# A change to a kernel

A Trainium2 kernel in raw Bass for eight cores. Each change is traced through the code before it is run; then its result is given, and at the end why.

## The inputs

From the reference program:

~~~python
D_MODEL = 2048
BATCH = 4
SEQ = 2048
DEPTH = 1
DEC_BATCH = 128
DEC_SEQ = 1
RWKV_HEADS = 16
HEAD_SIZE = 64
RWKV_WIDTH = RWKV_HEADS * HEAD_SIZE
LORA_RANK = 64
LRU_WIDTH = 1024
LRU_BLOCKS = 16
LRU_BLOCK = LRU_WIDTH // LRU_BLOCKS
CONV_W = 4
LRU_C = 8.0
SHIFT_W = 3 * RWKV_WIDTH + 2 * LORA_RANK
IN_W = SHIFT_W + RWKV_WIDTH + 2 * LRU_WIDTH + 2 * D_MODEL
RMS_EPS = 1e-6
GN_EPS = 1e-5 * HEAD_SIZE
def setup_inputs(seed: int = 0) -> dict:
    key = jax.random.key(seed)
    ks = jax.random.split(key, 32)
    f32 = jnp.float32
    L = DEPTH
    def nrm(k, shape, scale):
        return jax.random.normal(k, shape, f32) * scale
    a_c = jax.random.uniform(ks[26], (L, LRU_WIDTH), f32, minval=0.9, maxval=0.999)
    a_base = a_c ** (1.0 / LRU_C)
    lru_lambda = jnp.log(a_base) - jnp.log1p(-a_base)
    return {
        "x_prompt": nrm(ks[0], (BATCH, SEQ, D_MODEL), 1.0),
        "x_sample": nrm(ks[1], (DEC_BATCH, DEC_SEQ, D_MODEL), 1.0),
        "state_shift": nrm(ks[2], (L, DEC_BATCH, SHIFT_W), 1.0),
        "state_wkv": nrm(ks[3], (L, DEC_BATCH, RWKV_HEADS, HEAD_SIZE, HEAD_SIZE), 0.3),
        "state_conv": nrm(ks[4], (L, DEC_BATCH, CONV_W - 1, LRU_WIDTH), 1.0),
        "state_lru": nrm(ks[5], (L, DEC_BATCH, LRU_WIDTH), 0.5),
        "norm_g": 1.0 + nrm(ks[6], (L, D_MODEL), 0.02),
        "w_in": nrm(ks[7], (L, D_MODEL, IN_W), D_MODEL ** -0.5),
        "rwkv_mu": jax.random.uniform(ks[8], (L, SHIFT_W), f32),
        "w_decay0": jax.random.uniform(ks[9], (L, RWKV_WIDTH), f32, minval=-5.0, maxval=-0.5),
        "w_decay_up": nrm(ks[10], (L, LORA_RANK, RWKV_WIDTH), 0.5 * LORA_RANK ** -0.5),
        "w_iclr0": nrm(ks[11], (L, RWKV_WIDTH), 0.3),
        "w_iclr_up": nrm(ks[12], (L, LORA_RANK, RWKV_WIDTH), LORA_RANK ** -0.5),
        "k_k": 0.85 + nrm(ks[13], (L, RWKV_WIDTH), 0.05),
        "k_a": 1.0 + nrm(ks[14], (L, RWKV_WIDTH), 0.05),
        "r_k": nrm(ks[15], (L, RWKV_HEADS, HEAD_SIZE), 0.1),
        "ln_x_g": 1.0 + nrm(ks[16], (L, RWKV_WIDTH), 0.02),
        "ln_x_b": nrm(ks[17], (L, RWKV_WIDTH), 0.02),
        "w_out_rwkv": nrm(ks[18], (L, RWKV_WIDTH, D_MODEL), RWKV_WIDTH ** -0.5),
        "conv_w": nrm(ks[19], (L, CONV_W, LRU_WIDTH), CONV_W ** -0.5),
        "conv_b": nrm(ks[20], (L, LRU_WIDTH), 0.02),
        "lru_gx_w": nrm(ks[21], (L, LRU_BLOCKS, LRU_BLOCK, LRU_BLOCK), LRU_BLOCK ** -0.5),
        "lru_gx_b": nrm(ks[22], (L, LRU_WIDTH), 0.02),
        "lru_ga_w": nrm(ks[23], (L, LRU_BLOCKS, LRU_BLOCK, LRU_BLOCK), LRU_BLOCK ** -0.5),
        "lru_ga_b": nrm(ks[24], (L, LRU_WIDTH), 0.02),
        "lru_lambda": lru_lambda,
        "w_out_lru": nrm(ks[25], (L, LRU_WIDTH, D_MODEL), LRU_WIDTH ** -0.5),
        "w_out": nrm(ks[27], (L, D_MODEL, D_MODEL), D_MODEL ** -0.5),
        "final_norm_g": 1.0 + nrm(ks[28], (D_MODEL,), 0.02),
    }
~~~

## The kernel

This version passes the check below. Parts that the changes do not touch are left out, as marked.

~~~python
import numpy as np
import concourse.bass as bass
import concourse.mybir as mybir
from concourse.bass_utils import run_bass_kernel_spmd
F32 = mybir.dt.float32
BF16 = mybir.dt.bfloat16
AF = mybir.ActivationFunctionType
ALU = mybir.AluOpType
AX = mybir.AxisListType
NCORES = 8
D = 2048
CW = 1024
INW = 10368
SHW = 3200
PT = 512
NS = 16
NCOL = PT + NS
NCH = 8
G0, MU0, WD0, WI0, KK0, KA0, RK0, LG0, LB0, CW0, CB0, GXB0, GAB0, LAM0, NPV = (
    0, 16, 41, 49, 57, 65, 73, 81, 89, 97, 129, 137, 145, 153, 161)
DSC = 0.6065306597126334
ROWS = [slice(0, 64), slice(64, 128)]
FULL = [False, False, True, True]
SAMP = [False, False, False, True]
RINGS = {"z": [0, 1], "m": [3, 4], "p": [2, 5, 6], "c": [7], "mz": [0, 1, 2], "my": [4, 5, 6], "ms": [3, 7]}
NW = 6
NWO = 11
TILES = [8, 0, 1, 2, 3, 4, 5, 6, 7]
def unit(n):
    return n // 16 * 2 + n % 2, n % 16 // 2
class Plan:
    def __init__(self):
        self.steps = []
        self.order = {"P": [], "A": [], "D": []}
        self.bank = {}
        self.fills = [0] * 8
        self.turn = dict.fromkeys(RINGS, 0)
        self.blocks = []
        self.block = {}
        self.last = []
        self.num = {}
        self.count = {}
    def fix(self, key, b):
        self.bank.setdefault(key, []).append((b, self.fills[b]))
        self.fills[b] += 1
    def take(self, key, name, n=1):
        for _ in range(n):
            self.fix(key, RINGS[name][self.turn[name] % len(RINGS[name])])
            self.turn[name] += 1
    def use(self, name, where, key):
        if name not in self.block:
            self.block[name] = len(self.blocks)
            self.blocks.append((name, where))
            self.last.append(key)
        self.last[self.block[name]] = key
    def weights(self, st):
        k, p = st[:2]
        if k in COLUMN and st[-1] == 0:
            self.use((k, p // 2) + st[2:-1], COLUMN[k] + (st[3] * 8 if k == "z" else 0) + st[2], st[:-1])
        elif k == "z24":
            self.use((k, p // 2), 24, st)
    def add(self, *st):
        k = st[0]
        self.num[st] = self.count[k] = self.count.get(k, -1) + 1
        if k in ("mz", "my"):
            self.take(st, k, 2)
            self.take(st, "ms")
            if k == "mz":
                self.use(st, 49 + st[2] * 16 + st[1], st)
        elif k == "ot":
            self.take(st, "ms")
        elif k == "fo":
            for cg in range(4):
                self.fix(st, self.num[st] % 2 * 4 + cg)
        self.steps.append(st)
        for x in self.order.values():
            x.append(st)
COLUMN = {"z": 0, "rg": 25, "lz": 33, "lg": 41}
WEIGHT = {"z": 2, "rg": 2, "lz": 2, "lg": 2, "h": 1.5, "g": 1.5, "y": 2, "kks": 2, "bos": 2, "pm": 3, "pv": 3, "lora": 1,
          "sb": 3}
LANES = {"xs": (1.0, 13.0), "z0": (-2.0, -1.64), "lora0": (-1.61, -1.561), "kk0": (-1.501, -1.154), "cl0": (-1.354, -1.305), "kkr0": (-1.305, -1.256), "av0": (-1.256, -1.158), "ex0": (-1.158, -1.06), "a0": (-1.0, -0.7), "t0": (-0.7, -0.288), "t40": (-0.288, -0.205), "t50": (-0.205, -0.164), "ta0": (-0.164, -0.081), "pp0": (-0.081, -0.04), "h0": (-0.2, 0.94), "lz0": (-0.23, 0.0), "lc0": (0.34, 0.39), "la0": (0.53, 0.585), "lh0": (0.585, 0.64), "z1": (-2.0, -1.67), "lora1": (-1.55, -1.512), "kk1": (-1.512, -1.399), "cl1": (-1.399, -1.362), "kkr1": (-1.362, -1.324), "av1": (-1.324, -1.248), "bo1": (-1.248, -1.105), "ex1": (-1.135, -1.06), "a1": (-1.03, -0.663), "t1": (-0.663, -0.297), "t41": (-0.297, -0.223), "t51": (-0.223, -0.187), "ta1": (-0.187, -0.113), "pp1": (-0.113, -0.077), "rt1": (-0.077, -0.04), "h1": (-0.2, 0.745), "y1": (0.745, 0.94), "sb1": (1.21, 1.535), "pm1": (1.535, 1.596), "rg1": (1.596, 1.758), "pv1": (1.758, 1.819), "pn1": (1.839, 1.88), "lg1": (0.6, 0.87), "lz1": (-0.23, 0.0), "lc1": (0.34, 0.45), "la1": (0.53, 0.585), "lh1": (0.585, 0.64), "lb0": (0.17, 0.17), "lb1": (0.17, 0.17)}
def lane(steps, name, n):
    first, last = LANES[name + str(unit(n)[0] // 2)]
    w = [0 if st[0] in ("sh", "rs", "lc", "lo") else WEIGHT.get(st[0], 1) for st in steps]
    out, done, mid = [], 0, first
    for st, v in zip(steps, w):
        mid = first + (last - first) * (done + v / 2) / max(sum(w), 1) if v else mid
        out.append((n + mid, st))
        done += v
    return out
def quarters(*key):
    return [key + (q,) for q in range(4)]
def unit_steps(n):
    p, hp = unit(n)
    full = FULL[p]
    gs = range(2) if full else range(1)
    z = []
    for g in range(3) if full else (1, 2):
        z += quarters("z", p, hp, g) + [("sh", p, hp, g)]
    a = [("am", p, hp, 1, g) for g in gs] + [("y1", p, hp)] + [("am", p, hp, 0, g) for g in gs] + [("qa", p, hp)]
    a += [("lx", p, hp, 0, 0), ("ly", p, hp, 0), ("tk", p, hp, 0), ("tk", p, hp, 1)]
    t = []
    for lev in range(1, 4):
        t += [("lx", p, hp, lev, 0), ("lx", p, hp, lev, 1), ("ly", p, hp, lev)]
        if lev == 1:
            t.append(("wv", p, hp))
    parts = {
        "z": z, "lora": [("lora", p, hp)], "kk": [("kk", p, hp), ("kks", p, hp)], "cl": [("cl", p, hp)],
        "kkr": [("kkr", p, hp)], "av": [("av", p, hp), ("km", p, hp)], "ex": [("ex", p, hp), ("b2", p, hp)], "a": a, "t": t,
        "t4": [("ly", p, hp, 4), ("lx", p, hp, 4, 0)], "t5": [("lx", p, hp, 5, 0)],
        "ta": [("ta", p, hp, 0), ("ta", p, hp, 1)], "pp": [("pp", p, hp)],
        "h": [("h0", p, hp), ("g", p, hp)] + [("h", p, hp, ch) for ch in range(NCH)],
        "lz": quarters("lz", p, hp) + [("lc", p, hp)], "lb": [("lb", p, hp)], "lc": [("lgate", p, hp)], "la": [("la", p, hp)], "lh": [("lh", p, hp)]}
    if full:
        parts.update({
            "bo": [("bo", p, hp), ("bos", p, hp)], "rt": [("rt", p, hp)], "y": [("y", p, hp), ("ye", p, hp)],
            "pm": [("pm", p, hp)], "rg": quarters("rg", p, hp) + [("rs", p, hp)], "pv": [("pv", p, hp)],
            "pn": [("pn", p, hp), ("po", p, hp)], "lg": quarters("lg", p, hp) + [("lo", p, hp)]})
    if SAMP[p]:
        parts["sb"] = [("sb", p, hp, i) for i in range(5)] + [("sy", p, hp)]
    out = []
    for name, steps in parts.items():
        out += lane(steps, name, n)
    return out
def xstage(p):
    return [("x", p, t) for t in range(4)] + [("xt", p, k) for k in range(16)]
class Work:
    def __init__(self, us, after, banks):
        self.us, self.after, self.banks = us, after, banks
        self.place = self.start = self.end = None
def worklist():
    w = {}
    def op(st, engine, us, *after, banks=()):
        w[st, engine] = Work(us, list(after), list(banks))
# ... lines 135 to 149 left out
        st = ("z24", p)
        last = [(st, "D")]
# ... lines 152 to 163 left out
        def of(k, *rest, back=0):
            return (k,) + (unit(n - back) if n >= back else ("-", n)) + rest
        def projection(k, g, done):
            for q in range(4):
                st = of(k, *g, q)
                banks = []
                if q == 0:
                    banks.append(("z", 1, 1, done[:1]))
                if q == 3 and (samp or k == "z" and g == (0,) and p == 2):
                    banks.append(("m", 1, 1, done[-1:]))
                op(st, "P", 0.9 + 0.6 * len(banks) * (q == 3), (of(k, *g, q - 1), "P"), (("z24", p), "P"), banks=banks)
        def pe(st, us, engine, us2, *after, ring="p", n=1, more=(), times=1):
            op(st, "P", us, *after, banks=[(ring, n, times, [(st, engine)])])
            op(st, engine, us2, (st, "P"), *more)
        done = [of("b2", back=1), "D"]
        done = tuple(done)
# ... lines 180 to 185 left out
        st = of("lora")
# ... lines 187 to 238 left out
        st = of("lc")
# ... lines 240 to 243 left out
        done = [(of("lgate"), "A")]
# ... lines 245 to 268 left out
            for i in range(5):
                st = of("sb", i)
                op(st, "G", 2, (of("b2"), "A") if i == 0 else (of("sb", i - 1), "P"), (("sb", 3, hp - 1, 4), "P"), (("xts", 3), "D"))
                op(st, "P", 0.6, (st, "G"), banks=[("p", 2, 1, [(st, "D")])])
                op(st, "D", 1.4 if i == 1 else 2.7, (st, "P"), (of("sb", i - 1), "D"), (("sy", 3, hp - 1), "S"))
            op(of("sy"), "S", 8, (of("sb", 4), "D"))
    return w
AHEAD, HOP = 0.3, 0.15
def planned():
    plan = Plan()
    z0 = LANES["z0"][0]
    rows = [(-9 + i / 32, st) for i, st in enumerate(xstage(0) + [("z24", 0), ("zl", 0)])]
    rows += [(z0 + i / 32, st) for i, st in enumerate(xstage(1) + [("z24", 1), ("zl", 1)] + [("st", i) for i in range(5)])]
    xs = xstage(2) + xstage(3) + [("x", 3, 4), ("xts", 3)]
    rows += [(LANES["xs"][0] + (LANES["xs"][1] - LANES["xs"][0]) * i / len(xs), st) for i, st in enumerate(xs)]
    rows += [(13.6, ("z24", 2)), (13.6, ("zl", 2)), (13.9, ("z24", 3)), (13.9, ("zl", 3))]
    for n in range(32):
        rows += unit_steps(n)
    work = worklist()
    waiting = {e: {} for e in "PADGS"}
    begun = {}
    for place, st in sorted(rows, key=lambda row: row[0]):
        plan.num[st] = plan.count[st[0]] = plan.count.get(st[0], -1) + 1
        begun[st] = None
        for e in "PADGS":
# ... lines 294 to 299 left out
        x.banks = [(ring, n, times, [work[e] for e in empty]) for ring, n, times, empty in x.banks]
    free = dict.fromkeys("PADGS", 0.0)
    held = {}
    def empty(ring, now):
        return [b for b in RINGS[ring] if all(e.end is not None and e.end + HOP <= now for e in held.get(b, ()))]
    now = 0.0
    while any(waiting.values()):
        front = min(q[0].place for kinds in waiting.values() for q in kinds.values())
        idle = True
        for e, kinds in waiting.items():
# ... lines 310 to 331 left out
            for ring, n, times, by in best.banks:
                own = empty(ring, now)[:n]
                for b in own:
                    held[b] = by
                taken[ring] = own, times
            if taken:
                key = st[:-1] if st[0] in COLUMN else ("g",) + st[1:3] if st[0] == "h" else st
                if len(taken) == 2 and st[0] == "lgate":
                    for b, c in zip(taken["p"][0], taken["m"][0]):
                        plan.fix(key, b)
                        plan.fix(key, c)
                else:
                    for own, times in taken.values():
# ... lines 345 to 353 left out
        if idle:
            now = min([x for x in list(free.values()) if x > now] + [a.end + HOP for a in work.values()
                                                                    if a.end is not None and a.end + HOP > now + 1e-9])
    plan.steps = sorted(begun, key=lambda st: (begun[st] is None, begun[st]))
    plan.add("fence")
    for j in range(16):
        for st in (("mz", j, 0), ("mz", j, 1), ("my", j, 0), ("my", j, 1)):
            plan.add(*st)
        if j:
            plan.add("ot", j - 1)
    for t in TILES:
        plan.add("fo", t)
    return plan
def build():
    nc = bass.Bass("TRN2", target_bir_lowering=False)
    plan = planned()
    pe, act, dve, pool, sp = nc.tensor, nc.scalar, nc.vector, nc.gpsimd, nc.sync
    def din(name, shape):
        return nc.dram_tensor(name, shape, F32, kind="ExternalInput").ap()
    def dout(name, shape):
        return nc.dram_tensor(name, shape, F32, kind="ExternalOutput").ap()
# ... lines 375 to 402 left out
    def sb(name, shape, dt):
        return nc.sbuf_tensor("s_" + name, shape, dt).__enter__()
    pb = [nc.psum_tensor("pb%d" % i, [128, 512], F32).__enter__() for i in range(8)]
# ... lines 406 to 423 left out
    GXW = sb("GXW", [128, 8, 64], BF16)
    GAW = sb("GAW", [128, 8, 64], BF16)
# ... lines 426 to 442 left out
    SA = sb("SA", [128, NS], F32)
    hlast = sb("hlast", [128, 16, 1], BF16)
    LW = sb("LW", [128, 2 * PT + NS], BF16)
    hTB = sb("hTB", [128, 16, 2 * PT + NS], BF16)
    HA = sb("HA", [128, 16, 2 * PT + NS], BF16)
    hTA = HA
    ORT, OGT = HA[:, 0:8, :], HA[:, 8:16, :]
    HT = [hTA, hTB]
    WB = [sb("WB%d" % i, [128, 16, 128], BF16) for i in range(NW)]
    AN = 25344
    ARENA = sb("ARENA", [128, AN], F32)
    at = [0]
    def carve(nbytes, dt=F32):
        o = at[0]
        at[0] += nbytes // 4
        assert at[0] <= AN, at[0]
        x = ARENA[:, o:o + nbytes // 4]
        return x if dt == F32 else x.bitcast(BF16)
    def blocks(nbytes, *shape):
        x = carve(nbytes, BF16)
        if len(shape) == 2:
            return x.rearrange("p (c l) -> p c l", l=shape[1])
        return x.rearrange("p (w c l) -> p w c l", c=shape[1], l=shape[2])
    xn = carve(4 * D * 2, BF16).rearrange("p (t d) -> p t d", t=4)
    XT0 = carve(D * 4)
    end = at[0]
    at[0] = 0
# ... lines 470 to 472 left out
    DG = carve(NS * 64 * 2, BF16)
    BONb = [carve(NCOL * 2, BF16) for _ in range(4)]
    RTP = [blocks(1024, NCH, 64) for _ in range(2)]
    assert at[0] <= end
    at[0] = end
    Rt, Kt, Vt, CL, AI, KM, T2, T1 = [carve(NCOL * 4) for _ in range(8)]
    RKV = [Rt, Kt, Vt]
    EPt = carve(NCH * 65 * 4).rearrange("p (c l) -> p c l", l=65)
    lru0 = at[0]
    XP, XC, GX, GA, E2t, SG = [carve(NCOL * 4) for _ in range(6)]
    XT1 = ARENA[:, lru0:lru0 + D]
    XS = carve(NS * 4)
    XCB = carve(NCOL * 2, BF16)
    ARP = [blocks(2048, NCH, 128) for _ in range(2)]
    KTP, BTP, VBP = [[blocks(1024, NCH, 64) for _ in range(2)] for _ in range(3)]
    states = at[0]
    TOKP = [blocks(3072, 3, NCH, 64) for _ in range(2)]
    AW = blocks(2048, 2, NCH, 64)
    MSKP = [blocks(2048, 2, NCH, 64) for _ in range(2)]
    MSBP = [blocks(2048, 2, NCH, 64) for _ in range(2)]
    XQ = [blocks(2048, 2, NCH, 64) for _ in range(2)]
    YL = [blocks(1024, NCH, 64) for _ in range(2)]
    TAUP = [blocks(2048, 2, NCH, 64) for _ in range(2)]
    PTP = [blocks(1024, NCH, 64) for _ in range(2)]
    HBP = [blocks((NCH + 1) * 128, NCH + 1, 64) for _ in range(2)]
    HD = [carve(64 * 4) for _ in range(2)]
    STIN = [ARENA[0:NS, states + o:states + o + w] for o, w in ((0, SHW), (SHW, 3072), (SHW + 3072, 1024))]
    at[0] = 0
    MT = carve(16 * (2 * PT + NS) * 2, BF16).rearrange("p (j c) -> p j c", j=16)
    WOB = [[blocks(2048, 8, 128) for _ in range(2)] for _ in range(2)]
    GT = [[carve(PT * 4) for _ in range(2)] + [carve(NS * 4)] for _ in range(2)]
    STG = [carve(PT * 4) for _ in range(2)]
    JUNK = [WOB[q // 2][q % 2].rearrange("p a b -> p (a b)").bitcast(F32) for q in range(4)]
    WOUT = [carve(D * 2, BF16) for _ in range(NWO)]
    hflat = hTB[:].rearrange("p a b -> p (a b)").bitcast(F32)
    OUTB = [hflat[:, i * D:(i + 1) * D] for i in range(3)]
    FG = hflat[:, 3 * D:4 * D]
    def pv(off, i):
        return pvec[:, off + i:off + i + 1]
    def c3(t):
        return t[:, 0:PT].rearrange("p (c l) -> p c l", l=64)
    sems = {}
    def s(name):
        if name not in sems:
            sems[name] = nc.alloc_semaphore(name=name)
        return sems[name]
    def room(key, i=0):
        b, u = plan.bank[key][i]
        return s("done%d" % b), u
    def fill(key, i=0):
        return s("full%d" % plan.bank[key][i][0])
    def filled(key, i=0):
        b, u = plan.bank[key][i]
        return s("full%d" % b), u + 1
    def empty(key, i=0):
        return s("done%d" % plan.bank[key][i][0])
    def emptied(key, i=0):
        b, u = plan.bank[key][i]
        return s("done%d" % b), u + 1
    def num(*st):
        return plan.num[st]
    def ps(key, i=0):
        return pb[plan.bank[key][i][0]]
    def nu(p, hp):
        return p // 2 * 16 + hp * 2 + p % 2
    def fu(p, hp):
        return nu(p, hp) - 16
    def before(p, hp, k):
        return unit(nu(p, hp) - k)
    def ocols(p):
        return slice(p % 2 * PT, p % 2 * PT + width(p))
    def parts(p):
        return [slice(0, PT), slice(PT, NCOL)] if SAMP[p] else [slice(0, PT)]
    def width(p):
        return NCOL if SAMP[p] else PT
    def plan_am(p, hp, x):
        return [("am", p, hp, x, g) for g in (range(2) if FULL[p] else range(1))]
    def wslot(k):
        return WB[k % NW]
    def cols(p):
        return slice(p % 2 * PT, p % 2 * PT + PT)
# ... lines 554 to 558 left out
        def load(k):
            if k >= NW:
                pool.wait_ge(*filled(plan.last[k - NW], -1))
            if k < len(plan.blocks):
                where = w_in[plan.blocks[k][1]]
            else:
                where = wout_d[NWO + k - len(plan.blocks)]
            pool.dma_start(out=wslot(k)[:].rearrange("p a b -> p (a b)"), in_=where).then_inc(s("wb%d" % (k % NW)), 16)
        def load_branches(j):
            for i in range(2):
                if j >= 2:
                    pool.wait_ge(*filled(("my", j - 2, i), -1))
                pool.dma_start(out=WOB[j % 2][i].rearrange("p a b -> p (a b)"), in_=(worw_d, wolru_d)[i][j]).then_inc(
                    s("ab%d%d" % (j % 2, i)), 16)
            if 2 <= j < 2 + NWO:
                pool.dma_start(out=WOUT[j - 2], in_=wout_d[j - 2]).then_inc(s("ld_wo"), 16)
# ... lines 575 to 596 left out
        after = {}
# ... lines 598 to 600 left out
        for st in plan.steps:
# ... lines 602 to 625 left out
    for st in plan.steps:
# ... lines 627 to 630 left out
    STP = [(0, 0, 16), (0, 16, 9), (1, 0, 16), (1, 16, 8), (2, 0, 8)]
    OT = [[(shcP[0][:], 25), (hcar[:], 8)], [(convc[:, q, :], 8) for q in range(3)]]
# ... lines 633 to 635 left out
    def ot_dst(i):
        if i < 11:
            g = (i - 4) * 512
            return o_shs[:, g:min(g + 512, SHW)]
        g = (i - 11) % 2 * 512
        return o_lrus[:, g:g + 512] if i < 13 else o_convs[:, 2, g:g + 512]
# ... lines 642 to 645 left out
    def out_load(i):
        t = TILES[i]
        if t < 8:
            sp.dma_start(out=OUTB[i % 3], in_=xrows[2 + t // 4][t % 4 * 128:(t % 4 + 1) * 128, :]).then_inc(
                s("ld_ob%d" % (i % 3)), 16)
        else:
            sp.dma_start(out=OUTB[i % 3][0:NS, :], in_=xs_d[:, :]).then_inc(s("ld_ob%d" % (i % 3)), 16)
    def program_sp():
        sp.dma_start(out=pvec[:], in_=pvec_d[:, :]).then_inc(s("ld_pvec"), 16)
        sp.dma_start(out=flag[:], in_=flag_d[:, :]).then_inc(s("ld_flag"), 16)
        for st in plan.steps:
# ... lines 657 to 709 left out
            elif k == "fo":
                i, t = num(*st), st[1]
                if i == 0:
                    sp.wait_ge(*filled(("mz", 15, 1), -1))
                    sp.dma_start(out=FG, in_=fng_d.partition_broadcast(128)).then_inc(s("ld_fg"), 16)
                    for ii in range(3):
# ... lines 716 to 734 left out
    def program_pe():
        def ready(name):
            kb = plan.block[name]
            pe.wait_ge(s("wb%d" % (kb % NW)), 16 * (kb // NW + 1))
            return wslot(kb)
        def samples(key, i, wt, rhs, kcs=16):
            pe.wait_ge(*room(key, i))
            for kc in range(kcs):
                x = pe.matmul(ps(key, i)[:, 0:NS], lhsT=wt[:, kc, :], rhs=rhs[:, kc, 2 * PT:2 * PT + NS], start=(kc == 0),
                              stop=(kc == kcs - 1))
            x.then_inc(fill(key, i), 1)
        def head_sums(key, p, src, mat):
            for i, c in enumerate(parts(p)):
                pe.wait_ge(*room(key, i))
                pe.matmul(ps(key, i)[:, 0:c.stop - c.start], lhsT=mat[:], rhs=src[:, c], start=True,
                          stop=True).then_inc(fill(key, i), 1)
        def both(n=NCH, first=0):
            return [(ch, ROWS[h2]) for ch in range(first, first + n) for h2 in range(2)]
        pe.wait_ge(s("setup"), 1)
        for st in plan.order["P"]:
            k = st[0]
            p = st[1] if len(st) > 1 and k not in ("mz", "my", "ot", "fo", "st") else 0
            full = FULL[p]
            n = nu(p, st[2]) if len(st) > 2 and k not in ("mz", "my") else 0
            u = n % 2
            AR, KT, BT, VB, TOK, MSK, MSB, TAU, PT_, RT, HB = [x[u] for x in (
                ARP, KTP, BTP, VBP, TOKP, MSKP, MSBP, TAUP, PTP, RTP, HBP)]
            if k == "fence":
                pe.drain().then_inc(s("fence"), 1)
                pe.wait_ge(s("fence"), 3)
            elif k == "xt":
                kk = st[2]
                if kk == 0:
                    pe.wait_ge(s("xn"), num("x", p, 3) + 1)
                pe.wait_ge(*room(st))
                pv_ = ps(st)[:].bitcast(BF16)
                for t in range(4):
                    i = pe.transpose(pv_[:, t * 128:(t + 1) * 128], xn[:, t, kk * 128:(kk + 1) * 128], ident_b[:])
                i.then_inc(fill(st), 1)
            elif k == "xts":
                pe.wait_ge(s("xn"), 17)
                pe.wait_ge(*room(st))
                pv_ = ps(st)[:].bitcast(BF16)
                for kk in range(16):
# ... lines 779 to 781 left out
            elif k == "st":
                i = st[1]
                src, g0, m = STP[i]
                pe.wait_ge(s("ld_st%d" % src), 16)
                pe.wait_ge(*room(st))
                for q in range(m):
                    x = pe.transpose(ps(st)[:, q * NS:(q + 1) * NS], STIN[src][:, (g0 + q) * 128:(g0 + q + 1) * 128],
                                     ident_f[0:NS, 0:NS])
                x.then_inc(fill(st), 1)
            elif k == "z24":
                pe.wait_ge(*emptied(("xt", p, 15)))
                if p == 3:
                    pe.wait_ge(*emptied(("xts", 3)))
                wt = ready((k, p // 2))
                pe.wait_ge(*room(st))
                for kc in range(16):
                    i = pe.matmul(ps(st)[:, 0:PT], lhsT=wt[:, kc, :], rhs=HT[p // 2][:, kc, cols(p)], start=(kc == 0),
# ... lines 799 to 965 left out
            elif k == "y":
                pe.wait_ge(s("hb"), 7 * n + 7)
                pe.wait_ge(*emptied(("rt", p, st[2])))
                pe.wait_ge(*room(st))
                for ch, r in both():
                    o = ps(st)[r, ch * 64:(ch + 1) * 64]
# ... lines 972 to 975 left out
            elif k == "sb":
                hp, i5 = st[2:]
                pe.wait_ge(s("dg"), 5 * hp + i5 + 1)
                for hf in range(2):
                    pe.wait_ge(*room(st, hf))
                    pe.matmul(ps(st, hf)[:, 0:512], lhsT=ones_b[:], rhs=DG[:, hf * 512:(hf + 1) * 512], start=True,
                              stop=True).then_inc(fill(st, hf), 1)
# ... lines 983 to 990 left out
            elif k == "lgate":
# ... lines 992 to 998 left out
                for gw in (GXW, GAW):
                    for c in parts(p):
                        pe.wait_ge(*room(st, m))
                        for r in ROWS:
                            i = pe.matmul(ps(st, m)[r, 0:c.stop - c.start], lhsT=gw[r, lb, :], rhs=XCB[r, c], start=True,
                                          stop=True)
                        i.then_inc(fill(st, m), 1)
                        m += 1
            elif k == "mz":
                wt = ready(st)
                for h in range(2):
                    pe.wait_ge(*room(st, h))
                    for kc in range(16):
                        i = pe.matmul(ps(st, h)[:, 0:PT], lhsT=wt[:, kc, :], rhs=hTB[:, kc, cols(h)], start=(kc == 0),
                                      stop=(kc == 15))
                    i.then_inc(fill(st, h), 1)
                samples(st, 2, wt, hTB)
            elif k == "my":
                j, i2 = st[1:]
                src, wt = (ORT, OGT)[i2], WOB[j % 2][i2]
                pe.wait_ge(s("ab%d%d" % (j % 2, i2)), 16 * (j // 2 + 1))
                for h in range(2):
                    pe.wait_ge(*room(st, h))
                    for kc in range(8):
                        i = pe.matmul(ps(st, h)[:, 0:PT], lhsT=wt[:, kc, :], rhs=src[:, kc, cols(h)], start=(kc == 0),
# ... lines 1024 to 1026 left out
            elif k == "ot":
                pe.wait_ge(*room(st))
                for q, (src, m) in enumerate(OT[st[1]]):
                    i = pe.transpose(ps(st)[0:m, q * 128:(q + 1) * 128], src, ident_f[:])
                i.then_inc(fill(st), 1)
            elif k == "fo":
                t = st[1]
                m = 128 if t < 8 else NS
                if num(*st) == 0:
                    pe.wait_ge(s("mt"), 48)
                    pe.wait_ge(s("ld_wo"), 16 * NWO)
                for cg in range(4):
                    pe.wait_ge(*room(st, cg))
                    for j in range(16):
                        kb = len(plan.blocks) + j - NWO
# ... lines 1042 to 1047 left out
    def program_act():
        act.wait_ge(s("ld_pvec"), 16)
        act.activation(out=tq1[:], in_=pvec[:, LAM0:LAM0 + 8], func=AF.Exp, scale=-1.0).then_inc(s("lam"), 1)
        act.wait_ge(s("lam"), 2)
        act.activation(out=tq1[:], in_=tq2[:], func=AF.Ln).then_inc(s("lam"), 1)
        act.wait_ge(s("setup"), 1)
        for st in plan.order["A"]:
            k = st[0]
            p = st[1] if len(st) > 1 and k not in ("mz", "my", "ot", "fo", "st") else 0
            full, samp, ncol = FULL[p], SAMP[p], width(p)
            n = nu(p, st[2]) if len(st) > 2 and k not in ("mz", "my") else 0
            u = n % 2
            if k == "fence":
                act.drain().then_inc(s("fence"), 1)
                act.wait_ge(s("fence"), 3)
            elif k == "x":
                t, xi = st[2], num(*st)
# ... lines 1065 to 1072 left out
                act.activation(out=dst[0:m, :], in_=src[0:m, :], func=AF.Square,
                               accum_out=ssq[0:m, c:c + 1]).then_inc(s("xs"), 1)
                act.wait_ge(s("xs"), xi + 1)
                act.activation(out=tq1[0:m, c:c + 1], in_=ssq[0:m, c:c + 1], func=AF.Ln, scale=1.0 / D,
                               bias=xeps[0:m, 0:1]).then_inc(s("xl"), 1)
# ... lines 1078 to 1082 left out
            elif k in ("z24", "sh"):
# ... lines 1084 to 1086 left out
                if k == "sh" and n:
                    act.wait_ge(s("b2d"), n)
                    if samp and st[2]:
                        act.wait_ge(s("smp"), st[2])
                if k == "z24" and p >= 2:
                    act.wait_ge(*filled(("lora", p - 2, 7), -1))
# ... lines 1093 to 1140 left out
            elif k == "b2":
# ... lines 1142 to 1146 left out
                if samp:
                    SMP = SMP2[:, hp % 3]
# ... lines 1149 to 1239 left out
            elif k == "lb":
                lb = st[2]
                if n:
                    act.wait_ge(*filled(("lgate",) + before(p, lb, 1), -1))
                act.wait_ge(s("conv"), n + 1)
                if samp:
# ... lines 1246 to 1280 left out
                    act.wait_ge(s("og"), n - 16)
                key = ("lg",) + st[1:]
                for i, c in enumerate(parts(p)):
                    act.wait_ge(*filled(key, i))
                    x = act.activation(out=SG[:, c], in_=ps(key, i)[:, 0:c.stop - c.start], func=AF.Sigmoid)
                x.then_inc(s("sg"), 1)
            elif k == "mz":
                j, i2 = st[1:]
                for h in range(3):
                    w = PT if h < 2 else NS
                    act.wait_ge(*filled(st, h))
                    if j:
                        act.wait_ge(s("mt"), 3 * (j - 1) + h + 1)
                    act.activation(out=GT[i2][h], in_=ps(st, h)[:, 0:w], func=AF.Sigmoid).then_inc(empty(st, h), 1)
            elif k == "fo":
                i = num(*st)
                m = 128 if st[1] < 8 else NS
                for cg in range(4):
                    act.wait_ge(*emptied(st, cg))
                    x = act.activation(out=JUNK[cg][0:m, :], in_=OUTB[i % 3][0:m, cg * 512:(cg + 1) * 512], func=AF.Square,
# ... lines 1301 to 1308 left out
    def program_dve():
# ... lines 1310 to 1341 left out
        dve.memset(hcar[:], 0.0)
        dve.drain().then_inc(s("setup"), 1)
        dve.wait_ge(s("setup"), 1)
        cvn = 0
        for st in plan.order["D"]:
            k = st[0]
            p = st[1] if len(st) > 1 and k not in ("mz", "my", "ot", "fo", "st") else 0
            full, samp, ncol = FULL[p], SAMP[p], width(p)
            n = nu(p, st[2]) if len(st) > 2 and k not in ("mz", "my") else 0
            u = n % 2
            AR, MSK, MSB, HB = ARP[u], MSKP[u], MSBP[u], HBP[u]
            if k == "fence":
                dve.wait_ge(s("o_wkvs"), 16 * 8)
                dve.drain().then_inc(s("fence"), 1)
                dve.wait_ge(s("fence"), 3)
# ... lines 1357 to 1385 left out
            elif k in ("z24", "sh"):
# ... lines 1387 to 1394 left out
                if k == "sh" and st[3] == 2:
                    VB = VBP[u].rearrange("p c l -> p (c l)")
# ... lines 1397 to 1420 left out
                    dve.tensor_copy(out=VB, in_=Vt[:, 0:PT]).then_inc(s("vb"), 1)
# ... lines 1422 to 1465 left out
                dve.tensor_tensor(out=KTP[u], in0=c3(KM), in1=c3(CL), op=ALU.mult).then_inc(s("b2d"), 1)
# ... lines 1467 to 1532 left out
            elif k == "sb":
                hp, i5 = st[2:]
                SMP = SMP2[:, hp % 3]
# ... lines 1536 to 1662 left out
                    s("og"), 1)
            elif k == "my":
                j, i2 = st[1:]
                for h in range(3):
                    w, c = (PT, cols(h)) if h < 2 else (NS, slice(2 * PT, 2 * PT + NS))
                    dve.wait_ge(*filled(st, h))
                    dve.wait_ge(*emptied(("mz", j, i2), h))
                    dve.tensor_tensor(out=GT[i2][h], in0=ps(st, h)[:, 0:w], in1=GT[i2][h], op=ALU.mult).then_inc(
                        empty(st, h), 1)
                    if i2:
                        dve.wait_ge(*emptied(("my", j, 0), h))
                        dve.wait_ge(*emptied(st, h))
                        dve.tensor_tensor(out=MT[:, j, c], in0=GT[0][h], in1=GT[1][h], op=ALU.add).then_inc(s("mt"), 1)
            elif k == "ot":
                i = st[1]
                x = STG[i % 2]
                if stg_before[i]:
                    dve.wait_ge(s("o_stg%d" % (i % 2)), 16 * stg_before[i])
                dve.wait_ge(*filled(st))
# ... lines 1682 to 1713 left out
_CACHE = {}
def _pvec(inp):
    def colz(v):
        v = np.asarray(v, np.float32).reshape(-1)
        return v.reshape(-1, 128).T
    parts = [colz(inp["norm_g"][0]), colz(inp["rwkv_mu"][0]), colz(inp["w_decay0"][0]), colz(inp["w_iclr0"][0]),
             colz(inp["k_k"][0]), colz(inp["k_a"][0]), colz(inp["r_k"][0]), colz(inp["ln_x_g"][0]),
             colz(inp["ln_x_b"][0]), colz(inp["conv_w"][0]), colz(inp["conv_b"][0]), colz(inp["lru_gx_b"][0]),
             colz(inp["lru_ga_b"][0]), colz(inp["lru_lambda"][0])]
    pv = np.ascontiguousarray(np.concatenate(parts, axis=1), dtype=np.float32)
    assert pv.shape == (128, NPV), pv.shape
    return pv
def _blocks(w, rows, cols):
    w = np.asarray(w, np.float32)
    a, b = w.shape[0] // (rows * 128), w.shape[1] // cols
    w = w.reshape(a, rows, 128, b, cols).transpose(0, 3, 2, 1, 4)
    return np.ascontiguousarray(w.reshape(a, b, 128, rows * cols))
def kernel(**inp):
# ... lines 1732 to 1758 left out
    R = res.results
# ... lines 1760 to 1773 left out
~~~

## The check

Each version is built for the chip and then run in the instruction-level simulator with its race detector on. The run must end, and the outputs must be finite and agree with the reference within bounds. A version can fail by a data race, a semaphore race, a deadlock, NaN or inf, wrong values, a read of memory that it has not written, or a refusal by the build. The simulator fills memory that was never written with NaN and refuses most reads of bytes that still belong to an earlier tile.

## Change 1, to the kernel above

~~~diff
--- before.py
+++ after.py
@@ -22,9 +22,10 @@
 ROWS = [slice(0, 64), slice(64, 128)]
 FULL = [False, False, True, True]
 SAMP = [False, False, False, True]
-RINGS = {"z": [0, 1], "m": [3, 4], "p": [2, 5, 6], "c": [7], "mz": [0, 1, 2], "my": [4, 5, 6], "ms": [3, 7]}
+RINGS = {"z": [0, 1], "m": [3, 4], "p": [2, 5, 6], "c": [7], "mz": [0, 1, 2], "my": [4, 5, 6], "mzs": [3], "mys": [7]}
 NW = 6
-NWO = 11
+NWO = 10
+EARLY = 2
 TILES = [8, 0, 1, 2, 3, 4, 5, 6, 7]
 def unit(n):
     return n // 16 * 2 + n % 2, n % 16 // 2
@@ -59,16 +60,18 @@
             self.use((k, p // 2) + st[2:-1], COLUMN[k] + (st[3] * 8 if k == "z" else 0) + st[2], st[:-1])
         elif k == "z24":
             self.use((k, p // 2), 24, st)
+        elif k == "ez":
+            self.use(st[:3], 49 + st[2] * 16 + st[1], st[:3] + (2,))
     def add(self, *st):
         k = st[0]
         self.num[st] = self.count[k] = self.count.get(k, -1) + 1
         if k in ("mz", "my"):
             self.take(st, k, 2)
-            self.take(st, "ms")
+            self.take(st, k + "s")
             if k == "mz":
                 self.use(st, 49 + st[2] * 16 + st[1], st)
         elif k == "ot":
-            self.take(st, "ms")
+            self.take(st, "mys")
         elif k == "fo":
             for cg in range(4):
                 self.fix(st, self.num[st] % 2 * 4 + cg)
@@ -78,7 +81,7 @@
 COLUMN = {"z": 0, "rg": 25, "lz": 33, "lg": 41}
 WEIGHT = {"z": 2, "rg": 2, "lz": 2, "lg": 2, "h": 1.5, "g": 1.5, "y": 2, "kks": 2, "bos": 2, "pm": 3, "pv": 3, "lora": 1,
           "sb": 3}
-LANES = {"xs": (1.0, 13.0), "z0": (-2.0, -1.64), "lora0": (-1.61, -1.561), "kk0": (-1.501, -1.154), "cl0": (-1.354, -1.305), "kkr0": (-1.305, -1.256), "av0": (-1.256, -1.158), "ex0": (-1.158, -1.06), "a0": (-1.0, -0.7), "t0": (-0.7, -0.288), "t40": (-0.288, -0.205), "t50": (-0.205, -0.164), "ta0": (-0.164, -0.081), "pp0": (-0.081, -0.04), "h0": (-0.2, 0.94), "lz0": (-0.23, 0.0), "lc0": (0.34, 0.39), "la0": (0.53, 0.585), "lh0": (0.585, 0.64), "z1": (-2.0, -1.67), "lora1": (-1.55, -1.512), "kk1": (-1.512, -1.399), "cl1": (-1.399, -1.362), "kkr1": (-1.362, -1.324), "av1": (-1.324, -1.248), "bo1": (-1.248, -1.105), "ex1": (-1.135, -1.06), "a1": (-1.03, -0.663), "t1": (-0.663, -0.297), "t41": (-0.297, -0.223), "t51": (-0.223, -0.187), "ta1": (-0.187, -0.113), "pp1": (-0.113, -0.077), "rt1": (-0.077, -0.04), "h1": (-0.2, 0.745), "y1": (0.745, 0.94), "sb1": (1.21, 1.535), "pm1": (1.535, 1.596), "rg1": (1.596, 1.758), "pv1": (1.758, 1.819), "pn1": (1.839, 1.88), "lg1": (0.6, 0.87), "lz1": (-0.23, 0.0), "lc1": (0.34, 0.45), "la1": (0.53, 0.585), "lh1": (0.585, 0.64), "lb0": (0.17, 0.17), "lb1": (0.17, 0.17)}
+LANES = {"ez": (31.0, 33.0), "xs": (1.0, 13.0), "z0": (-2.0, -1.64), "lora0": (-1.61, -1.561), "kk0": (-1.501, -1.154), "cl0": (-1.354, -1.305), "kkr0": (-1.305, -1.256), "av0": (-1.256, -1.158), "ex0": (-1.158, -1.06), "a0": (-1.0, -0.7), "t0": (-0.7, -0.288), "t40": (-0.288, -0.205), "t50": (-0.205, -0.164), "ta0": (-0.164, -0.081), "pp0": (-0.081, -0.04), "h0": (-0.2, 0.94), "lz0": (-0.23, 0.0), "lc0": (0.34, 0.39), "la0": (0.53, 0.585), "lh0": (0.585, 0.64), "z1": (-2.0, -1.67), "lora1": (-1.55, -1.512), "kk1": (-1.512, -1.399), "cl1": (-1.399, -1.362), "kkr1": (-1.362, -1.324), "av1": (-1.324, -1.248), "bo1": (-1.248, -1.105), "ex1": (-1.135, -1.06), "a1": (-1.03, -0.663), "t1": (-0.663, -0.297), "t41": (-0.297, -0.223), "t51": (-0.223, -0.187), "ta1": (-0.187, -0.113), "pp1": (-0.113, -0.077), "rt1": (-0.077, -0.04), "h1": (-0.2, 0.745), "y1": (0.745, 0.94), "sb1": (1.21, 1.535), "pm1": (1.535, 1.596), "rg1": (1.596, 1.758), "pv1": (1.758, 1.819), "pn1": (1.839, 1.88), "lg1": (0.6, 0.87), "lz1": (-0.23, 0.0), "lc1": (0.34, 0.45), "la1": (0.53, 0.585), "lh1": (0.585, 0.64), "lb0": (0.17, 0.17), "lb1": (0.17, 0.17)}
 def lane(steps, name, n):
     first, last = LANES[name + str(unit(n)[0] // 2)]
     w = [0 if st[0] in ("sh", "rs", "lc", "lo") else WEIGHT.get(st[0], 1) for st in steps]
@@ -272,7 +275,19 @@
                 op(st, "P", 0.6, (st, "G"), banks=[("p", 2, 1, [(st, "D")])])
                 op(st, "D", 1.4 if i == 1 else 2.7, (st, "P"), (of("sb", i - 1), "D"), (("sy", 3, hp - 1), "S"))
             op(of("sy"), "S", 8, (of("sb", 4), "D"))
+    before = ("b2", 3, 7)
+    for st in gate_steps():
+        key = st[:4]
+        done = [(key + (3,) if len(st) == 5 else st, "A")]
+        banks = [] if st[-1] and len(st) == 5 else [("z" if len(st) == 5 else "m", 1, 1, done)]
+        op(st, "P", 1.6 if len(st) == 5 else 0.9, (before, "P"), (("xts", 3), "D"), banks=banks)
+        if done[0][0] == st:
+            op(st, "A", 0.5 if len(st) == 5 else 0.2, (st, "P"), (("b2", 3, 7), "D"), (("b2", 3, 7), "A"), (("bos", 3, 7), "D"))
+        before = st
     return w
+def gate_steps():
+    return [("ez", j, i) + x for j in range(EARLY) for i in range(2)
+            for x in [(h, q) for h in range(2) for q in range(4)] + [(2,)]]
 AHEAD, HOP = 0.3, 0.15
 def planned():
     plan = Plan()
@@ -284,6 +299,8 @@
     rows += [(13.6, ("z24", 2)), (13.6, ("zl", 2)), (13.9, ("z24", 3)), (13.9, ("zl", 3))]
     for n in range(32):
         rows += unit_steps(n)
+    gates, (first, last) = gate_steps(), LANES["ez"]
+    rows += [(first + (last - first) * i / len(gates), st) for i, st in enumerate(gates)]
     work = worklist()
     waiting = {e: {} for e in "PADGS"}
     begun = {}
@@ -335,7 +352,7 @@
                     held[b] = by
                 taken[ring] = own, times
             if taken:
-                key = st[:-1] if st[0] in COLUMN else ("g",) + st[1:3] if st[0] == "h" else st
+                key = st[:-1] if st[0] in COLUMN else ("g",) + st[1:3] if st[0] == "h" else st[:4] if st[0] == "ez" else st
                 if len(taken) == 2 and st[0] == "lgate":
                     for b, c in zip(taken["p"][0], taken["m"][0]):
                         plan.fix(key, b)
@@ -357,8 +374,12 @@
     plan.steps = sorted(begun, key=lambda st: (begun[st] is None, begun[st]))
     plan.add("fence")
     for j in range(16):
-        for st in (("mz", j, 0), ("mz", j, 1), ("my", j, 0), ("my", j, 1)):
-            plan.add(*st)
+        if j + EARLY < 16:
+            plan.add("mz", j + EARLY, 0)
+        plan.add("my", j, 0)
+        plan.add("my", j, 1)
+        if j + EARLY < 16:
+            plan.add("mz", j + EARLY, 1)
         if j:
             plan.add("ot", j - 1)
     for t in TILES:
@@ -477,6 +498,7 @@
     at[0] = end
     Rt, Kt, Vt, CL, AI, KM, T2, T1 = [carve(NCOL * 4) for _ in range(8)]
     RKV = [Rt, Kt, Vt]
+    elem = at[0]
     EPt = carve(NCH * 65 * 4).rearrange("p (c l) -> p c l", l=65)
     lru0 = at[0]
     XP, XC, GX, GA, E2t, SG = [carve(NCOL * 4) for _ in range(6)]
@@ -498,12 +520,15 @@
     HD = [carve(64 * 4) for _ in range(2)]
     STIN = [ARENA[0:NS, states + o:states + o + w] for o, w in ((0, SHW), (SHW, 3072), (SHW + 3072, 1024))]
     at[0] = 0
+    WOUT = [carve(D * 2, BF16) for _ in range(6)]
+    assert at[0] == end
+    GT = [[[carve(PT * 4) for _ in range(2)] + [carve(NS * 4)] for _ in range(2)] for _ in range(EARLY)]
+    assert at[0] <= elem
     MT = carve(16 * (2 * PT + NS) * 2, BF16).rearrange("p (j c) -> p j c", j=16)
     WOB = [[blocks(2048, 8, 128) for _ in range(2)] for _ in range(2)]
-    GT = [[carve(PT * 4) for _ in range(2)] + [carve(NS * 4)] for _ in range(2)]
-    STG = [carve(PT * 4) for _ in range(2)]
+    STG = [carve(PT * 4), LW[:].bitcast(F32)[:, 0:PT]]
     JUNK = [WOB[q // 2][q % 2].rearrange("p a b -> p (a b)").bitcast(F32) for q in range(4)]
-    WOUT = [carve(D * 2, BF16) for _ in range(NWO)]
+    WOUT += [carve(D * 2, BF16) for _ in range(NWO - 6)]
     hflat = hTB[:].rearrange("p a b -> p (a b)").bitcast(F32)
     OUTB = [hflat[:, i * D:(i + 1) * D] for i in range(3)]
     FG = hflat[:, 3 * D:4 * D]
@@ -753,9 +778,9 @@
         pe.wait_ge(s("setup"), 1)
         for st in plan.order["P"]:
             k = st[0]
-            p = st[1] if len(st) > 1 and k not in ("mz", "my", "ot", "fo", "st") else 0
+            p = st[1] if len(st) > 1 and k not in ("ez", "mz", "my", "ot", "fo", "st") else 0
             full = FULL[p]
-            n = nu(p, st[2]) if len(st) > 2 and k not in ("mz", "my") else 0
+            n = nu(p, st[2]) if len(st) > 2 and k not in ("ez", "mz", "my") else 0
             u = n % 2
             AR, KT, BT, VB, TOK, MSK, MSB, TAU, PT_, RT, HB = [x[u] for x in (
                 ARP, KTP, BTP, VBP, TOKP, MSKP, MSBP, TAUP, PTP, RTP, HBP)]
@@ -1004,6 +1029,20 @@
                                           stop=True)
                         i.then_inc(fill(st, m), 1)
                         m += 1
+            elif k == "ez":
+                key = st[:4]
+                wt = ready(st[:3]) if st[3:] == (0, 0) else wslot(plan.block[st[:3]])
+                if st[3] == 2:
+                    samples(key, 0, wt, hTB)
+                else:
+                    h, q = st[3:]
+                    if q == 0:
+                        pe.wait_ge(*room(key))
+                    for kc in range(4 * q, 4 * q + 4):
+                        i = pe.matmul(ps(key)[:, 0:PT], lhsT=wt[:, kc, :], rhs=hTB[:, kc, cols(h)], start=(kc == 0),
+                                      stop=(kc == 15))
+                    if q == 3:
+                        i.then_inc(fill(key), 1)
             elif k == "mz":
                 wt = ready(st)
                 for h in range(2):
@@ -1053,9 +1092,9 @@
         act.wait_ge(s("setup"), 1)
         for st in plan.order["A"]:
             k = st[0]
-            p = st[1] if len(st) > 1 and k not in ("mz", "my", "ot", "fo", "st") else 0
+            p = st[1] if len(st) > 1 and k not in ("ez", "mz", "my", "ot", "fo", "st") else 0
             full, samp, ncol = FULL[p], SAMP[p], width(p)
-            n = nu(p, st[2]) if len(st) > 2 and k not in ("mz", "my") else 0
+            n = nu(p, st[2]) if len(st) > 2 and k not in ("ez", "mz", "my") else 0
             u = n % 2
             if k == "fence":
                 act.drain().then_inc(s("fence"), 1)
@@ -1284,14 +1323,24 @@
                     act.wait_ge(*filled(key, i))
                     x = act.activation(out=SG[:, c], in_=ps(key, i)[:, 0:c.stop - c.start], func=AF.Sigmoid)
                 x.then_inc(s("sg"), 1)
+            elif k == "ez":
+                j, i2, h = st[1:4]
+                key = st[:4]
+                if j == 0 and i2 == 0 and h == 0:
+                    act.wait_ge(s("b2d"), 32)
+                    act.wait_ge(s("smp"), 8)
+                    act.wait_ge(s("vb"), 16)
+                    for i in range(2):
+                        act.wait_ge(*emptied(("bos", 3, 7), i))
+                act.wait_ge(*filled(key))
+                act.activation(out=GT[j][i2][h], in_=ps(key)[:, 0:PT if h < 2 else NS], func=AF.Sigmoid).then_inc(empty(key), 1)
             elif k == "mz":
                 j, i2 = st[1:]
                 for h in range(3):
                     w = PT if h < 2 else NS
                     act.wait_ge(*filled(st, h))
-                    if j:
-                        act.wait_ge(s("mt"), 3 * (j - 1) + h + 1)
-                    act.activation(out=GT[i2][h], in_=ps(st, h)[:, 0:w], func=AF.Sigmoid).then_inc(empty(st, h), 1)
+                    act.wait_ge(s("mt"), 3 * (j - EARLY) + h + 1)
+                    act.activation(out=GT[j % EARLY][i2][h], in_=ps(st, h)[:, 0:w], func=AF.Sigmoid).then_inc(empty(st, h), 1)
             elif k == "fo":
                 i = num(*st)
                 m = 128 if st[1] < 8 else NS
@@ -1345,9 +1394,9 @@
         cvn = 0
         for st in plan.order["D"]:
             k = st[0]
-            p = st[1] if len(st) > 1 and k not in ("mz", "my", "ot", "fo", "st") else 0
+            p = st[1] if len(st) > 1 and k not in ("ez", "mz", "my", "ot", "fo", "st") else 0
             full, samp, ncol = FULL[p], SAMP[p], width(p)
-            n = nu(p, st[2]) if len(st) > 2 and k not in ("mz", "my") else 0
+            n = nu(p, st[2]) if len(st) > 2 and k not in ("ez", "mz", "my") else 0
             u = n % 2
             AR, MSK, MSB, HB = ARP[u], MSKP[u], MSBP[u], HBP[u]
             if k == "fence":
@@ -1666,13 +1715,14 @@
                 for h in range(3):
                     w, c = (PT, cols(h)) if h < 2 else (NS, slice(2 * PT, 2 * PT + NS))
                     dve.wait_ge(*filled(st, h))
-                    dve.wait_ge(*emptied(("mz", j, i2), h))
-                    dve.tensor_tensor(out=GT[i2][h], in0=ps(st, h)[:, 0:w], in1=GT[i2][h], op=ALU.mult).then_inc(
+                    dve.wait_ge(*(emptied(("ez", j, i2, h)) if j < EARLY else emptied(("mz", j, i2), h)))
+                    g = GT[j % EARLY]
+                    dve.tensor_tensor(out=g[i2][h], in0=ps(st, h)[:, 0:w], in1=g[i2][h], op=ALU.mult).then_inc(
                         empty(st, h), 1)
                     if i2:
                         dve.wait_ge(*emptied(("my", j, 0), h))
                         dve.wait_ge(*emptied(st, h))
-                        dve.tensor_tensor(out=MT[:, j, c], in0=GT[0][h], in1=GT[1][h], op=ALU.add).then_inc(s("mt"), 1)
+                        dve.tensor_tensor(out=MT[:, j, c], in0=g[0][h], in1=g[1][h], op=ALU.add).then_inc(s("mt"), 1)
             elif k == "ot":
                 i = st[1]
                 x = STG[i % 2]
~~~

### Trace

1. The diff, hunk by hunk.
- RINGS: "ms" splits into "mzs" [3] and "mys" [7]; NWO goes from 11 to 10; EARLY = 2.
- `weights`: blocks named `st[:3]` for "ez". `add`: samples go to k+"s", "ot" to bank 7.
- LANES: "ez" at 31.0 to 33.0.
- worklist and `gate_steps`: 36 "ez" steps on P, 12 of them ending on A, rings "z" and "m".
- planned: rows for "ez", the key `st[:4]`, a new order after the fence.
- ARENA: WOUT[0:6], then GT[2][2][3], then MT, WOB, one STG; STG[1] on LW; the rest of WOUT.
- PE, ACT: an "ez" branch; ACT "mz" waits on `mt` with j-EARLY; DVE "my" reads GT[j % EARLY].

2. Do the arena sums hold? xn 16384 + XT0 8192 = 24576 bytes = `end`; six WOUT of 4096 = 24576, so `assert at[0] == end` holds. GT is 4 x (2048+2048+64) = 16640, to 41216. `elem` = 24576 + 8 x 2112 = 41472, so `assert at[0] <= elem` holds. MT 33280 gives 74496, WOB 8192 gives 82688, STG 2048 gives 84736, four WOUT 16384 gives 101120. AN x 4 = 101376. It fits by 256 bytes. LW is 1040 bf16 = 2080 bytes = 520 fp32, of which 512 are taken. `JUNK` needs WOB, carved before it.

3. Are the "ez" keys consistent? `("ez",0,0,0,0)` has banks (`st[-1]` is 0) and fixes `("ez",0,0,0)`; q = 1..3 have none; `("ez",0,0,2)` has length 4, so it takes "m" and fixes itself. PE fills once per key: at q == 3, or in `samples`. ACT's work exists for q == 3 and for h == 2, with one `empty(key)` each. So every fill has one emptying. The block's last key `st[:3] + (2,)` is one of these, so `filled(plan.last[..], -1)` resolves. The first dependency names `("b2",3,7)` on P; the code that resolves dependencies is left out, though other lines name `("-", n)` keys, which match no step.

4. Does PE read hTB and the weights after they are written? `ready(st[:3])` runs at `st[3:] == (0, 0)`, and later steps use the same slot in PE order. hTB columns for p = 2, 3 and samples were awaited at "z24" with `emptied(("xt", p, 15))` and `emptied(("xts", 3))`; z24 sits at 13.6 and 13.9 against 31.0, and "ez" also depends on `("xts", 3)` D. The accumulation has `start=(kc == 0)` in q 0 only, into a bank that `room(key)` reserved; other steps between the quarters use other banks, and the zero region is one bank (the Trainium skill, PSUM page).

5. Can the weight ring lock? Near the end blocks come first-used about as: rg hp6 (29.6, last 30.76), lz hp7 (29.77, last 31.0), lg hp7 (30.6, last 31.87), ez00 31.0, ez01 31.5, rg hp7 (31.6, last 32.76), ez10 32.0, ez11 32.5, mz(2,0). With NW = 6, ez10 needs rg hp6 finished, ez11 needs lz hp7, mz(2,0) needs lg hp7, each finished sooner. No cycle in that order. The load placement in program_pool is left out.

6. GT lies on Rt, Kt, Vt, CL, AI, KM, T2, T1, and ACT now writes it before the fence. Who still reads these? Before its first write ACT waits `b2d` 32 (DVE's KM x CL product of the last unit), `smp` 8 (the shift of hp waits `smp` at hp, so one per hp, 8 after hp 7), `vb` 16 (the Vt copy) and both parts of `emptied(("bos",3,7), i)`. No write by ACT of unit 31's own "b2" can come later, as the planner lists `(("b2", 3, 7), "A")` before it. The LRU buffers, EPt and XCB start at `elem` or beyond, outside GT. Whether the left-out pm, pv, pn or sb lines use T1 or T2 as scratch cannot be read; the printed lines show no such reader.

7. Could the wait in step 6 starve PE? ACT holds z banks 0 and 1 until b2 and bos of unit 31 are done on DVE. Those steps sit near 29.9, before "ez" at 31.0, and need no z bank. The planner gives ACT's "ez" the same dependencies. No cycle.

8. After the fence, first trip. PE: mz(2,0) fills 0, 1, 3. ACT there waits `mt` >= 1. my(0,0) fills 4, 5, 7; DVE needs only `emptied(("ez",0,0,h))`. my(0,1) fills 6, 4, 7; DVE multiplies and adds, `mt` 1, 2, 3. ACT then empties 0, 1, 3. PE mz(2,1) takes 2, 0, 3. Trip j = 1: mz(3,0) takes 1, 2, 3, freed by mz(2,*), whose waits are `mt` 1..3, already met; my(1,*) take 5, 6 and 4, 5 with bank 7; ot(0) takes bank 7 after my(1,1), in the same order on DVE. Middle, j = 8: mz(10,*) waits `mt` 25..27, the sums of my(8,1). Last, j = 13: mz(15,1); j = 14 and 15 have only my and ot. Nothing waits on a later PE step.

9. Is GT overwritten too early? ACT mz(j) writes GT[j % 2][i2][h] after `mt` >= 3(j-2)+h+1, which is the addition of my(j-2,1) at h, the last reader. For j = 2, h = 2 that is 3. DVE's multiply waits for the emptied key of the writer. Closed by `3 * (j - EARLY) + h + 1`.

10. The output weights. WOUT has 10 rows, j = 2..11 load them, `ld_wo` 160 = 16 x NWO. The other 6 go through WB, exactly NW slots, with kb = len(plan.blocks) + j - 10. The first WOUT load waits for my(0,1), past PE's fence, so DG, BONb and RTP underneath are dead. WOB now lies over AW, MSKP and MSBP; the gate of its first two loads is left out, so nothing printed shows it going ahead of the fence.

11. hTB at the tail: SP waits for the last fill of `("mz", 15, 1)`, still the last PE reader, before FG and OUTB overwrite it. STG[1] on LW is written only in "ot", past the fence; LW's readers, the lora matmuls, precede it.

12. Weighing. Counts, banks, slots and sums agree, and no printed line shows a fault. The riskiest new access is ACT's first GT write over Rt..T1 before the fence; the waits on `b2d` 32, `smp` 8, `vb` 16 and bos close it as far as the lines go. Should something fail, a race through a left-out reader there, or through an early WOB load, comes first. The forecast is that the version passes.

Verdict before the run: it passes the check (chance of passing: 79 in 100).

### Result

The version passed the check. It also gave the right result on a Trainium2 chip.

## Why change 1 passed

A near version deadlocked:

~~~text
DeadlockException: Deadlock detected!
simulate(): machine quiescent with 5 timeline(s) still parked — deadlock:
  Core 0: PE waits for ACT, ACT waits for DVE, DVE waits for PE.
  Core 0: PE is stuck at I-24811 (EventSemaphore, just before kernel.py:768): done3 (Sem144) is 179 and must be >= 180. ACT I-31620 (Activation, kernel.py:1343) would add 1, but comes 1 instruction after I-31619, where ACT is stuck; 42 more instructions would add to it.
[cut]
~~~

From that version to this one:

~~~diff
--- before.py
+++ after.py
@@ -23,5 +23,5 @@
 FULL = [False, False, True, True]
 SAMP = [False, False, False, True]
-RINGS = {"z": [0, 1], "m": [3, 4], "p": [2, 5, 6], "c": [7], "mz": [0, 1, 2], "my": [4, 5, 6], "ms": [3, 7]}
+RINGS = {"z": [0, 1], "m": [3, 4], "p": [2, 5, 6], "c": [7], "mz": [0, 1, 2], "my": [4, 5, 6], "mzs": [3], "mys": [7]}
 NW = 6
 NWO = 10
@@ -68,9 +68,9 @@
         if k in ("mz", "my"):
             self.take(st, k, 2)
-            self.take(st, "ms")
+            self.take(st, k + "s")
             if k == "mz":
                 self.use(st, 49 + st[2] * 16 + st[1], st)
         elif k == "ot":
-            self.take(st, "ms")
+            self.take(st, "mys")
         elif k == "fo":
             for cg in range(4):
~~~

The riskiest place is the tail. `plan.add("mz", j + EARLY, 0)` now precedes `my(j,*)`, yet ACT empties that mz only after `act.wait_ge(s("mt"), 3 * (j - EARLY) + h + 1)`. So mz(2,0), h = 2, keeps its sample bank until `mt` is 3, the addition of my(0,1), a later PE step. This is safe only if that my needs no bank which mz holds. `"mzs": [3], "mys": [7]` with `self.take(st, k + "s")` ensures it.

In the near version "ms" alternated 3, 7: mz(2,0) took bank 3, my(0,0) bank 7, my(0,1) bank 3. PE waited for bank 3, ACT for `mt`, DVE for that fill: the message's PE, ACT, DVE cycle. The step pair is likely, since no step is named, but the count fits. Of 75 "ms" takes 38 fall on bank 3, and "fo" adds 5; less the stuck one, 42 remain, as printed.

The old kernel shared "ms" safely: both mz(j) waited for sums of my(j-1,1), already issued by PE. The rule comes from the code and the message: a bank awaited by PE must not be freed only through PE's own later work.

The trace in hindsight. The forecast was right. Step 8 decided it: its banks are correct, with mz samples on 3 and my samples on 7, though it never says that this split is what prevents the cycle. Its close is false: "Nothing waits on a later PE step". Emptying mz(10,0) waits on `mt` 25 to 27, the sums of my(8,1), which PE issues after mz(10,0). Step 5 guessed block order from lane places. Step 6 rested on left-out readers of T1 and T2 and on left-out increments of `smp`; step 10 on the unseen gate of the first WOB loads. The passing run settles these doubts for the simulator, and the right result was also seen on a chip.

To carry over. When a step is issued ahead of the work that lets its PSUM bank be emptied, check that this later work takes no bank from the same ring, sample banks included.
